# A change to a kernel

A Trainium2 kernel in Tile. Each change is traced through the code before it is run; then its result is given, and at the end why.

## The inputs

From the reference program:

~~~python
D_MODEL = 1024
BATCH = 1
SEQ = 128
DEPTH = 2
DEC_BATCH = 1
DEC_SEQ = 256
PAST_LEN = 128
GRID_W = 64
ATT_HEADS = 8
ATT_KV_HEADS = 2
ATT_GROUP = ATT_HEADS // ATT_KV_HEADS
HEAD_DIM = 64
WINDOW = 128
ATT_BLOCK = 128
ROPE_BASE = 10000.0
GLA_HEADS = 4
GLA_DK = 64
GLA_DV = 128
GLA_RANK = 16
GLA_TAU = 16.0
GLA_CHUNK = 64
POOL_GROUPS = 4
POOL_GROUP_DIM = 128
POOL_WINDOWS = (2, 4, 8, 16)
D_FF = -(-8 * D_MODEL // (3 * 256)) * 256
ATT_Q = ATT_HEADS * HEAD_DIM
ATT_KV = ATT_KV_HEADS * HEAD_DIM
GLA_QK = GLA_HEADS * GLA_DK
GLA_VW = GLA_HEADS * GLA_DV
POOL_W = POOL_GROUPS * POOL_GROUP_DIM
IN_SPLITS = (ATT_Q, ATT_KV, ATT_KV, GLA_QK, GLA_QK, GLA_VW, GLA_VW, GLA_RANK, GLA_RANK, POOL_W, D_MODEL, D_MODEL, D_MODEL)
IN_WIDTH = sum(IN_SPLITS)
EPS = 1e-6
NEG = -1e30
kernel_name = 'hybrid_dit_prefix_ctx_step'
_drawn_inputs = setup_inputs
def setup_inputs(seed: int = 0) -> dict:
    key = jax.random.key(seed)
    ks = jax.random.split(key, 32)
    f32 = jnp.float32
    nrm = lambda k, shape, s: jax.random.normal(k, shape, f32) * s
    gain = lambda k, shape: 1.0 + 0.02 * jax.random.normal(k, shape, f32)
    D = D_MODEL
    return {
        'x_prompt': nrm(ks[0], (BATCH, SEQ, D), 1.0),
        'x_sample': nrm(ks[1], (DEC_BATCH, DEC_SEQ, D), 1.0),
        'c': nrm(ks[2], (DEC_BATCH, D), 1.0),
        'cache_k': nrm(ks[3], (DEC_BATCH, DEPTH, PAST_LEN, ATT_KV_HEADS, HEAD_DIM), 1.0),
        'cache_v': nrm(ks[4], (DEC_BATCH, DEPTH, PAST_LEN, ATT_KV_HEADS, HEAD_DIM), 1.0),
        'state_gla': nrm(ks[5], (DEC_BATCH, DEPTH, 2, GLA_HEADS, GLA_DK, GLA_DV), 1.0),
        'c_ctx': nrm(ks[6], (D,), 1.0),
        'w_in': nrm(ks[7], (DEPTH, D, IN_WIDTH), D ** -0.5),
        'g_qn': gain(ks[8], (DEPTH, HEAD_DIM)),
        'g_kn': gain(ks[9], (DEPTH, HEAD_DIM)),
        'att_sink': nrm(ks[10], (DEPTH, ATT_HEADS), 0.5),
        'w_gate2': nrm(ks[11], (DEPTH, 2, GLA_RANK, GLA_QK), GLA_RANK ** -0.5),
        'b_gate2': nrm(ks[12], (DEPTH, 2, GLA_QK), 0.1),
        'g_gla_out': gain(ks[13], (DEPTH, GLA_DV)),
        'w_pool': nrm(ks[14], (DEPTH, POOL_GROUPS, POOL_GROUP_DIM, POOL_GROUP_DIM), POOL_GROUP_DIM ** -0.5),
        'pool_scale': 1.0 + 0.1 * jax.random.normal(ks[15], (DEPTH, POOL_W), f32),
        'w_br_a': nrm(ks[16], (DEPTH, ATT_Q, D), ATT_Q ** -0.5),
        'w_br_b': nrm(ks[17], (DEPTH, GLA_VW, D), GLA_VW ** -0.5),
        'w_br_c': nrm(ks[18], (DEPTH, POOL_W, D), POOL_W ** -0.5),
        'w_out': nrm(ks[19], (DEPTH, D, D), D ** -0.5),
        'g_norm1': gain(ks[20], (DEPTH, D)),
        'g_norm2': gain(ks[21], (DEPTH, D)),
        'w_mod': nrm(ks[22], (DEPTH, D, 6 * D), D ** -0.5),
        'b_mod': nrm(ks[23], (DEPTH, 6 * D), 0.02),
        'w_ff_gate': nrm(ks[24], (DEPTH, D, D_FF), D ** -0.5),
        'w_ff_up': nrm(ks[25], (DEPTH, D, D_FF), D ** -0.5),
        'w_ff_down': nrm(ks[26], (DEPTH, D_FF, D), D_FF ** -0.5),
    }
def setup_inputs(seed=0):
    import zlib
    import numpy as np
    out = dict(_drawn_inputs(seed))
    spreads = {}
    factors = {'state_gla': 4.734,
     'g_qn': 24.329,
     'att_sink': 64.0,
     'g_gla_out': 7.114,
     'g_norm1': 2.952,
     'g_norm2': 2.8}
    for name, (base, spread) in spreads.items():
        noise = np.random.default_rng([zlib.crc32(name.encode()), seed]).standard_normal(out[name].shape)
        drawn = base * np.exp(spread * noise) if base else spread * noise
        out[name] = __import__('jax').numpy.asarray(drawn.astype(out[name].dtype))
    for name, factor in factors.items():
        out[name] = (out[name] * factor).astype(out[name].dtype)
    return out
~~~

## The kernel

This version passes the check below. Parts that the changes do not touch are left out, as marked.

~~~python
from contextlib import ExitStack
import concourse.bass as bass
import concourse.tile as tile
from concourse import mybir
from concourse._compat import with_exitstack
F32 = mybir.dt.float32
F32R = mybir.dt.float32r
U8 = mybir.dt.uint8
AF = mybir.ActivationFunctionType
ALU = mybir.AluOpType
AX = mybir.AxisListType
D = 1024
KT = D // 128
TC = 128
T = 384
NF = 22
L = 2
EPS = 1e-6
GLA_DV = 128
LEVELS = (128, 64, 32, 16, 8, 4, 2)
SEG = ((0, 128), (128, 384))
# ... lines 22 to 24 left out
class Kern:
# ... lines 26 to 28 left out
        self.sb = pool("sb", 1)
        self.ps = pool("ps", 1, space=bass.MemoryType.PSUM)
# ... lines 31 to 34 left out
        self.raw = {}
# ... lines 36 to 43 left out
        self.fillq = []
        self.accq = []
        self.low = []
# ... lines 47 to 49 left out
        self.modT = {}
        self.modfin = {}
# ... lines 52 to 54 left out
        self.held = []
    def nm(self, s):
        self.nctr += 1
        return f"{s}_{self.nctr}"
    def t(self, tag, shape, dt=F32, bufs=1):
        return self.sb.tile(shape, dt, tag=tag, name=self.nm(tag), bufs=bufs)
    def mid(self, i, shape, dt=F32):
        return self.t(f"m{i}", shape, dt)
    def ev(self):
        return self.t("ev", [128, T], bufs=4)
    def p(self, tag, shape=(128, 512), bufs=1):
        return self.ps.tile(list(shape), F32, tag=tag, name=self.nm(tag), bufs=bufs)
    def pd(self):
        return self.p("d", bufs=3)
    def psa(self, hold=False):
        while self.sa_i % 4 in self.held:
            self.sa_i += 1
        i = self.sa_i % 4
        self.sa_i += 1
        if hold:
            self.held.append(i)
        return self.p(f"s{i}")
# ... lines 77 to 83 left out
    def seg(self, units, fn, ticks=1):
        self.segs.append((units, fn, ticks))
    def run_low(self):
        low, self.low = self.low, []
# ... lines 88 to 137 left out
        for units, fn, ticks in self.segs:
# ... lines 139 to 156 left out
        for _ in range(n):
# ... lines 158 to 164 left out
    def flush(self):
        late, self.late = self.late, []
        self.mark = 0
        for f in late:
            f()
    def join(self, gen):
        self.flush()
        for _ in gen:
            self.flush()
        if gen in self.threads:
            self.threads.remove(gen)
    def mm3(self, ps, u, nk, xs, k0, first, last, col=0, width=128):
# ... lines 177 to 180 left out
        for w, xi in ((h, 0), (h, 1), (l, 0)):
            for k in range(nk):
                nc.tensor.matmul(ps, w[:, k * width + col:k * width + col + 128], xs[xi](k0 + k),
                                 start=first and n == 0, stop=last and n == tot - 1)
                n += 1
# ... lines 186 to 192 stand in the diff
            for ps, u in zip(pss, us):
                h, l = self.wt[u]
                nc.tensor.matmul(ps, h[:, c], xs[0](k), start=k == 0, stop=False)
                nc.tensor.matmul(ps, l[:, c], xs[0](k), start=False, stop=False)
# ... lines 197 to 202 stand in the diff
    def split_out(self, h, l, v):
        self.nc.scalar.activation(h, v, AF.Copy)
        self.late.append(lambda: self.nc.vector.tensor_tensor(l, v, h.bitcast(F32), op=ALU.subtract))
    def head(self):
        nc, a, t = self.nc, self.a, self.t
        ch = self.t("pr", [16, 128], bufs=4)
# ... lines 209 to 219 left out
        self.cst = t("cst", [128, 4])
        for i, v in enumerate((EPS, 1.0, 1.0 / D)):
            nc.vector.memset(self.cst[:, i:i + 1], v)
        self.sc = t("sc", [128, 8, 32])
        nc.vector.memset(self.sc, 0.0)
        self.one = t("one", [128, 128])
        nc.vector.memset(self.one, 1.0)
# ... lines 227 to 230 left out
        for i in (0, 33):
            nc.gpsimd.memset(self.pick[:, i:i + 1], 1.0)
        for i in (0, 34):
# ... lines 234 to 255 stand in the diff
            nc.scalar.activation(junk, self.xraw[c], AF.Square, accum_out=ss[:, c:c + 1])
        for n in range(3):
            self.x_t(n)
        rs = t("rs4", [128, 3])
        self.rsqrt_n(rs, ss, 3, 1.0 / D)
        self.dg0 = self.diag(rs)
    def x_t(self, n):
        nc = self.nc
        ps = self.psa()
# ... lines 265 to 267 left out
    def plan_start(self, rows, row_fn, load_gl):
        nc, a = self.nc, self.a
        st = {}
        w_mod = a["w_mod"][0]
        um, ur = {}, {}
        for n in range(KT + 1):
            if n < KT:
                um[n] = [self.unit(("mod0", n, v), self.w_cols(w_mod, v * D + n * 128), 0,
# ... lines 276 to 300 left out
        def post(n):
            raw = st.pop(n)
            pt = self.psa()
            for v in range(2):
                nc.tensor.transpose(pt[:, v * 128:v * 128 + 128], raw[:, v * 128:v * 128 + 128], self.ident)
            m = self.modT[0]
            ab = m[:, n:n + 9:8, :]
            src = pt[:, 0:256].rearrange("p (v j c) -> p v c j", v=2, j=4)[:, :, 0:2, :]
            nc.vector.tensor_reduce(ab, src, axis=AX.X, op=ALU.add)
            vec = self.vec[0]
            bm = vec[:, V_BMOD + n:V_BMOD + n + 9:8]
            nc.vector.tensor_tensor(ab, ab, bm.unsqueeze(2).to_broadcast([128, 2, 2]), op=ALU.add)
            nc.vector.tensor_scalar(m[:, 8 + n], m[:, 8 + n], 1.0, vec[:, V_N1 + n:V_N1 + n + 1],
                                    op0=ALU.add, op1=ALU.mult)
            self.hn(0, n, 8, 0, self.rs0)()
        self.modfin[0, 0] = self.modfin[0, 1] = iter(())
# ... lines 317 to 349 left out
        for _ in range(8):
# ... lines 351 to 357 left out
        for _ in range(8):
# ... lines 359 to 361 left out
    def prep_vec(self, l, part):
        nc = self.nc
        c0, c1 = ((0, V_N2), (V_N2, NV))[part]
        ps = self.psa()
# ... lines 366 to 373 left out
    def load_vec(self, l):
        nc, a = self.nc, self.a
        rows = lambda x: x.rearrange("(k p) -> k p", p=128)
        v = self.vraw[l, 0] = self.t("pr", [V_N2, 128], bufs=4)
        nc.sync.dma_start(v[V_BMOD:V_BMOD + 48], rows(a["b_mod"][l]))
        nc.sync.dma_start(v[V_N1:V_N1 + 8], rows(a["g_norm1"][l]))
        v = self.vraw[l, 1] = self.t("pr", [NV - V_N2, 128], bufs=4)
        at = lambda i, n=1: v[i - V_N2:i - V_N2 + n]
        q = nc.gpsimd
        q.dma_start(at(V_N2, 8), rows(a["g_norm2"][l]))
        q.dma_start(at(V_PS, 4), rows(a["pool_scale"][l]))
# ... lines 385 to 389 left out
    def mod_vec(self, l, v):
        st = {}
        def step(kt, mid):
# ... lines 393 to 400 stand in the diff
                                     start=kt == 0, stop=kt == KT - 1, tile_position=(0, 32 * j))
                if kt == KT - 1:
                    self.modfin[l, v] = self.spawn(self.mod_fin(l, v, st["ps"]))
            return [self.mod_unit(l, v, kt, mid)], fn, 0
        return [lambda mid, kt=kt: step(kt, mid) for kt in range(KT)]
    def mod_unit(self, l, v, kt, mid=None):
        return self.unit(("mod", l, v, kt), lambda tl: self.nc.sync.dma_start(
            tl, self.a["w_mod"][l][kt * 128:kt * 128 + 128, v * D:v * D + D]), 0, mid)
    def mod_vec_acc(self, l, v):
        st = {}
        def step(kt):
            def fn(u):
                nc = self.nc
                if kt == 0:
                    st["acc"] = [self.t(n, [128, 1024]) for n in ("P", "A")]
                for c, acc in enumerate(st["acc"]):
                    s = self.sc[:, kt, c:c + 1]
                    if kt == 0:
                        nc.vector.tensor_scalar(acc, self.raw[u], s, None, op0=ALU.mult)
                    else:
                        nc.vector.scalar_tensor_tensor(out=acc, in0=self.raw[u], scalar=s, in1=acc,
                                                       op0=ALU.mult, op1=ALU.add)
                if kt == KT - 1:
                    self.modfin[l, v] = self.spawn(fin())
            return [self.mod_unit(l, v, kt)], fn, 0
        def fin():
            yield
            yield
            ps = self.psa()
            for c, acc in enumerate(st["acc"]):
                for j in range(4):
                    self.nc.tensor.matmul(ps[32 * j:32 * j + 32, 0:256], self.pick[:, 32 * c:32 * c + 32],
                                          acc[:, j * 256:j * 256 + 256], start=c == 0, stop=c == 1,
                                          tile_position=(0, 32 * j))
            yield from self.mod_fin(l, v, ps)
        return [lambda kt=kt: step(kt) for kt in range(KT)]
    def filler(self, n=1):
        self.run_later(self.fill_units([None] * n), n)
    def fill_units(self, mids):
        return [self.fillq.pop(0)(m) for m in mids if self.fillq]
    def run_later(self, steps, n):
        for _ in range(min(n, len(steps))):
            self.seg(*steps.pop(0))
    def mod_fin(self, l, v, ps):
# ... lines 445 to 452 stand in the diff
            yield
        pt = self.psa()
        for b in range(2):
            nc.tensor.transpose(pt[:, b * 128:b * 128 + 128], raw[:, b * 128:b * 128 + 128], self.ident)
        m = self.modT[l]
# ... lines 458 to 461 left out
        nc.vector.tensor_tensor(dst, p4[:, :, :, 0:2], bm.unsqueeze(3).to_broadcast([128, 4, 2, 2]), op=ALU.add)
        if v == 1:
            self.scale1(l, 8, V_N1)
        elif v == 4:
            self.scale1(l, 32, V_N2)
        elif v in (2, 5):
            nc.vector.tensor_scalar(m[:, v * 8:v * 8 + 8], m[:, v * 8:v * 8 + 8], 0.5, None, op0=ALU.mult)
    def scale1(self, l, f, vg):
        m = self.modT[l]
        self.nc.vector.scalar_tensor_tensor(
# ... lines 472 to 490 stand in the diff
    def rsqrt_g(self, y, ms, n, scale, shape=lambda v: v):
        nc = self.nc
        r = self.t("rsmall", [128, 2, 48], bufs=1)
        v, t1 = r[:, 0, 0:n], r[:, 1, 0:n]
        nc.scalar.activation(shape(y), ms, AF.Sqrt, bias=self.cst[:, 0:1], scale=scale)
        yield
        nc.vector.tensor_scalar(shape(v), ms, scale, EPS, op0=ALU.mult, op1=ALU.add)
        nc.vector.reciprocal(y, y)
        nc.vector.tensor_tensor(t1, y, y, op=ALU.mult)
        nc.vector.tensor_tensor(t1, t1, v, op=ALU.mult)
        nc.vector.tensor_scalar(t1, t1, -0.5, 1.5, op0=ALU.mult, op1=ALU.add)
# ... lines 502 to 517 stand in the diff
                                     self.ident.unsqueeze(1).to_broadcast([128, 3, 128]),
                                     y.unsqueeze(2).to_broadcast([128, 3, 128]), op=ALU.mult)
        return dg
    def hn(self, l, n, fa, fb, rs):
        nc = self.nc
        m = self.modT[l]
        tmp = self.ev()
        for v, (c0, c1) in enumerate(SEG):
            nc.vector.scalar_tensor_tensor(out=tmp[:, c0:c1], in0=self.x[n][:, c0:c1],
                                           scalar=m[:, fa + n, v:v + 1], in1=rs[:, c0:c1],
                                           op0=ALU.mult, op1=ALU.mult)
        for v, (c0, c1) in enumerate(SEG):
            nc.scalar.activation(self.hh[n][:, c0:c1], tmp[:, c0:c1], AF.Identity, bias=m[:, fb + n, v:v + 1])
# ... lines 531 to 537 stand in the diff
                                               scalar=m[:, fb + n, v:v + 1],
# ... lines 539 to 556 stand in the diff
            nc.vector.scalar_tensor_tensor(out=self.x[n][:, c0:c1], in0=ps[:, c0:c1],
                                           scalar=self.modT[l][:, fg + n, v:v + 1], in1=self.x[n][:, c0:c1],
                                           op0=ALU.mult, op1=ALU.add)
    def gla_gates(self, l, gl, wg):
        nc = self.nc
        P = self.P = self.t("P", [128, 12, 129])
# ... lines 563 to 565 left out
        for q in range(4):
# ... lines 567 to 569 left out
            nc.tensor.matmul(ps, wg[:, q * 128:q * 128 + 128], gl)
            b = self.vec[l][:, V_BG + q:V_BG + q + 1]
            nc.scalar.activation(E[:, q, :], ps, AF.Abs, bias=b)
            nc.vector.tensor_scalar(N[:, q, :], ps, b, 0.0, op0=ALU.add, op1=ALU.min)
            if q % 2:
                nc.scalar.activation(E[:, q - 1:q + 1, :], E[:, q - 1:q + 1, :], AF.Exp, scale=-1.0)
# ... lines 576 to 588 left out
    def gla(self, l, st):
        nc, P = self.nc, self.P
        qk = st["qbkb"]
        qk2 = qk.rearrange("p (s i) t -> p s (i t)", s=2)
        A = self.t("A", [128, 12, 128])
# ... lines 594 to 606 left out
        ps = self.psg()
# ... lines 608 to 613 left out
        def subs(li):
            B = LEVELS[li]
            W = B // 2
# ... lines 617 to 635 left out
        def products(li):
            B = LEVELS[li]
# ... lines 638 to 702 left out
        nc.scalar.activation(Ek, Ek, AF.Exp, scale=1.0 / 16)
# ... lines 704 to 712 left out
        ps = self.psg()
# ... lines 714 to 744 left out
        for i in range(2):
            for c in range(2):
                cs = slice(c * 128, c * 128 + 128)
# ... lines 748 to 752 left out
        nc.scalar.activation(Qi, Qi, AF.Exp, scale=1.0 / 16)
# ... lines 754 to 760 left out
        tmp = self.mid(4, [128, 3, 512])
        rbs = st["rbs"]
        ss = self.t("ss", [128, 12])
        for c in range(3):
            pg = self.psg()
            for h in range(4):
# ... lines 767 to 769 left out
                if c:
                    cs = slice((c - 1) * 128, c * 128)
# ... lines 772 to 783 left out
        rs = self.t("rso", [128, 12])
# ... lines 785 to 794 left out
        for c in range(3):
# ... lines 796 to 798 left out
            cs = slice(c * 128, c * 128 + 128)
# ... lines 800 to 810 left out
        nc.vector.tensor_tensor(dst, src, cs, op=ALU.mult)
# ... lines 812 to 816 left out
        ps = self.psa()
# ... lines 818 to 823 left out
    def attn(self, l, st):
# ... lines 825 to 830 left out
        ps = self.psa()
# ... lines 832 to 840 left out
        ps = self.psa()
# ... lines 842 to 853 left out
        ps = self.psa()
# ... lines 855 to 857 left out
        kn = st["k"]
        nc.vector.tensor_tensor(kn, kn, ps[:, 0:T], op=ALU.mult)
        KA = st["KA"] = self.t("KA", [128, T])
# ... lines 861 to 864 left out
        ps = self.psa()
# ... lines 866 to 882 left out
        def score(u):
            blk, j, v = units[u]
            W = 128 if blk == 0 else 384
            kk = st["k"][:, 0:128] if blk == 0 else st["KA"]
# ... lines 887 to 894 left out
            nm = self.t("nm", [128, 4], bufs=4)
# ... lines 896 to 900 left out
        def expo(u):
            ps, nm, W, r, h = prob[u]
# ... lines 903 to 907 left out
        def scale(u):
            e, nm, W = prob[u]
# ... lines 910 to 912 left out
        def trans(u):
            blk, j, v = units[u]
            nk = 1 if blk == 0 else 3
            e = prob.pop(u)[0]
            if v == 0:
                pTs[u // 2] = self.t("pT", [128, 2, T], bufs=2)
            ps = self.psa()
            for c in range(nk):
                nc.tensor.transpose(ps[:, c * 128:c * 128 + 128], e[:, c * 128:c * 128 + 128], self.ident)
            nc.scalar.activation(pTs[u // 2][:, v, 0:nk * 128], ps[:, 0:nk * 128], AF.Copy)
        def pv(w):
            blk, j, _ = units[2 * w]
            vidx = (0,) if blk == 0 else (1, 2, 3)
            qs = slice(blk * 128, blk * 128 + 128)
            pT = pTs.pop(w)
            ps = self.psa()
            for c in range(len(vidx)):
                for v in range(2):
                    nc.tensor.matmul(ps[64 * v:64 * v + 64, 0:128], vt[:, vidx[c], 64 * v:64 * v + 64],
                                     pT[:, v, c * 128:c * 128 + 128], start=c == 0, stop=c == len(vidx) - 1,
# ... lines 933 to 941 stand in the diff
            if s >= 6 and s % 2 == 0:
                pv((s - 6) // 2)
            if 2 <= s < n + 2:
                scale(s - 2)
# ... lines 946 to 981 left out
    def w_cols(self, w, c0, nk=KT, k0=0, width=128):
# ... lines 983 to 985 left out
    def plan_layer(self, l):
        nc, a = self.nc, self.a
        st = {}
        w_in = a["w_in"][l]
        ucol = lambda key, c0: self.unit((l, key), self.w_cols(w_in, c0))
# ... lines 991 to 993 left out
        def rows(k):
            def dma(tl):
                ks = slice(k * 128, k * 128 + 128)
                nc.sync.dma_start(tl[:, 0:512], w_in[ks, C_QB:C_QB + 512])
            return self.unit((l, "row", k), dma, 512)
        def begin():
            st["misc"] = m = self.mid(7, [128, 1536])
            st["wg"] = wg = m[:, 1024:1536]
            nc.gpsimd.memset(wg, 0.0)
            for g in range(4):
                for d in range(2):
                    r = 32 * g + 16 * d
                    nc.sync.dma_start(wg[r:r + 16, d * 256:d * 256 + 256], a["w_gate2"][l, d])
            st["gl"] = self.t("vf", [128, T])
# ... lines 1008 to 1014 left out
        def row_fn(u, k):
            if k == 0:
                st["z"] = [self.pd() for _ in range(3)] + [
                    self.psa(hold=True), self.psa(hold=True) if l else self.p("m")]
# ... lines 1019 to 1047 stand in the diff
                    self.spawn(self.setup())
                st["gla"] = self.spawn(self.gla_all(l, st))
        if l == 0:
# ... lines 1051 to 1068 stand in the diff
                self.mm3(ps[:, 0:T], u, KT, self.xs, 0, True, True)
                evac(ps[:, 0:T])
            self.seg([ucol(key, c0) if u is None else u], fn)
        self.seg([], begin2, 0)
        for g in range(4):
            def uc_evac(ps, g=g):
                if g == 0:
                    u0 = self.mid(10, [128, 3, 416])
                    u1 = self.mid(11, [128, 3, 416])
                    st["uc"] = [u0[:, 0], u0[:, 1], u0[:, 2], u1[:, 0]]
                    st["pw"] = [u1[:, 1], u1[:, 2]]
                    st["oc"] = (self.mid(4, [128, 4, T], F32R), self.mid(5, [128, 4, T], F32R))
                m = st["uc"][g]
                for c0, c1 in ((0, 8), (136, 152), (408, 416)):
                    nc.gpsimd.memset(m[:, c0:c1], 0.0)
                nc.scalar.activation(m[:, 8:136], ps[:, 0:128], AF.Copy)
                nc.scalar.activation(m[:, 152:408], ps[:, 128:384], AF.Copy)
# ... lines 1086 to 1103 left out
        for j in range(4):
            def q_dma(tl, j=j):
                d3 = tl.rearrange("p (k c) -> p k c", k=KT)
                for v in range(2):
                    c0 = v * 256 + j * 64
                    nc.sync.dma_start(d3[:, :, v * 64:v * 64 + 64],
                                      w_in[:, c0:c0 + 64].rearrange("(k p) c -> p k c", p=128))
            def q_fn(u, j=j):
                ps = self.pd()
                self.mm3(ps[:, 0:T], u, KT, self.xs, 0, True, True)
                sq = self.t("pr", [128, T], bufs=4)
                st.setdefault("qsq", []).append(sq)
                nc.scalar.activation(sq, ps[:, 0:T], AF.Square)
                nc.scalar.activation(st["q"][:, j, :], ps[:, 0:T], AF.Copy,
                                     scale=self.vec[l][:, V_QN:V_QN + 1])
# ... lines 1119 to 1122 left out
        for s in range(4):
            def vb_fn(u, s=s):
                h, lo = self.wt[u]
# ... lines 1126 to 1128 left out
                for z, w in ((0, h), (1, h), (0, lo)):
                    for k in range(2):
                        kk = 2 * s + k
# ... lines 1132 to 1138 left out
                if s == 3:
                    st["vb"] = self.mid(2, [128, 3, 512])
                    for c in range(3):
                        if c == 1:
                            nc.vector.tensor_copy(st["vb"][:, c, :], vps[c])
                        else:
                            nc.scalar.activation(st["vb"][:, c, :], vps[c], AF.Copy)
            self.seg([self.unit((l, "vb", s), self.w_cols(w_in, C_VB, nk=2, k0=2 * s, width=512))], vb_fn)
        for h in range(4):
            def rb_evac(ps, h=h):
                if h == 0:
                    st["rbs"] = self.mid(3, [128, 4, T])
                tt = self.t("tt", [128, T], bufs=2)
                nc.scalar.activation(tt, ps, AF.Tanh, scale=0.5)
                def late():
                    nc.vector.scalar_tensor_tensor(out=st["rbs"][:, (h % 2) * 2 + h // 2, :], in0=tt, scalar=1.0,
                                                   in1=ps, op0=ALU.add, op1=ALU.mult)
# ... lines 1156 to 1163 stand in the diff
                ws = w[:, n2 * 256:n2 * 256 + 256]
                if perm:
                    for v in range(2):
                        nc.sync.dma_start(d3[64 * v:64 * v + 64],
                                          ws[v * 256:v * 256 + 256].rearrange("(j d) c -> d j c", j=4))
                else:
                    nc.sync.dma_start(d3, ws.rearrange("(k p) c -> p k c", p=128))
            return fn
        def branch(name, wname, c_gate, before, xs, perm, finish, last=False):
            for n2 in range(4):
                hold = {}
                def g_fn(u, n2=n2, i=0, hold=hold):
                    ps = self.pd()
                    self.mm3(ps[:, 0:T], u, KT, self.xs, 0, True, True)
                    tt = hold[i] = self.t("tt", [128, T], bufs=2)
                    nc.scalar.activation(tt, ps[:, 0:T], AF.Tanh, scale=0.5)
# ... lines 1180 to 1186 stand in the diff
                    if n2 == 0:
                        before()
                    x2 = xs()
                    h, lo = self.wt[u]
                    ps = [self.pd()[:, 0:T] for i in range(2)]
                    for w, xi in ((h, 0), (h, 1), (lo, 0)):
                        for i in range(2):
                            for k in range(4):
                                nc.tensor.matmul(ps[i], w[:, k * 256 + i * 128:k * 256 + i * 128 + 128], x2[xi](k),
                                                 start=w is h and xi == 0 and k == 0, stop=w is lo and k == 3)
# ... lines 1197 to 1199 left out
                    for i in range(2):
                        finish(2 * n2 + i, hold[i], ps[i])
                    if n2 == 3:
                        st[name + "_done"] = True
                self.seg([ub], b_fn)
        def fin_c(n, tt, ps):
# ... lines 1206 to 1213 left out
        def fin_b(n, tt, ps):
            if n % 4 == 0:
                st.setdefault("mix", {})[n // 4] = (
                    self.mid(4 + n // 4, [128, 4, T], F32R), self.mid(2 + n // 4, [128, 4, T], F32R))
            nc.vector.scalar_tensor_tensor(out=tt, in0=tt, scalar=1.0, in1=ps, op0=ALU.add, op1=ALU.mult)
            nc.vector.tensor_tensor(tt, tt, st["M"][n // 4][:, n % 4, :], op=ALU.add)
            h, lo = st["mix"][n // 4]
            self.split_out(h[:, n % 4, :], lo[:, n % 4, :], tt)
        two = lambda k1, k2=None: (lambda: tuple(
            (lambda k, z=z: st[k1][z][:, k, :]) for z in range(2)))
        def before_c():
            self.join(st["pool"])
        branch("c", "w_br_c", C_GC, before_c, two("oc"), False, fin_c)
        def before_a():
            self.join(st["attn"])
# ... lines 1229 to 1231 left out
        def before_b():
            self.join(st["gla"])
        ob = lambda: tuple((lambda k, z=z: st["ob"][z][:, (k % 2) * 2 + k // 2, :]) for z in range(2))
# ... lines 1235 to 1248 stand in the diff
            out_evac(0, p0[:, 0:T])
            out_evac(1, p1[:, 0:T])
        uo = lambda n: self.unit((l, "wo", n), self.w_cols(a["w_out"][l], n * 128))
        self.seg([uo(0), uo(1)], out_first)
        for n in range(2, KT):
            def o_fn(u, n=n):
                ps = self.pd()
# ... lines 1256 to 1277 stand in the diff
            self.late.append(lambda: nc.vector.scalar_tensor_tensor(
                out=tt, in0=tt, scalar=1.0, in1=pg, op0=ALU.add, op1=ALU.mult))
            return tt
        def act_u(j, tt, pu):
            if j % 4 == 0:
                g = j // 4
                if g < NF // 4:
                    st["u"][g] = (self.mid(2 * g, [128, 4, T], F32R), self.mid(2 * g + 1, [128, 4, T], F32R))
                else:
                    m = self.mid(2 * g, [128, 4, T], F32R)
                    st["u"][g] = (m[:, 0:2], m[:, 2:4])
# ... lines 1289 to 1307 stand in the diff
                    ps = self.pd()
                    self.mm3(ps[:, 0:T], u, KT, self.xs, 0, True, True)
                    hold[0] = act_g(ps[:, 0:T])
                def fu(u, j=j, hold=hold):
                    ps = self.pd()
# ... lines 1313 to 1321 stand in the diff
            for k0, nk in ((0, 8), (8, 7), (15, 7)):
                u = self.unit((l, "fd", n, k0), self.w_cols(a["w_ff_down"][l], n * 128, nk=nk, k0=k0), nk * 128)
                def fn(u, n=n, k0=k0, nk=nk, hold=hold):
                    if k0 == 0:
                        self.flush()
                        hold[0] = self.pd()
# ... lines 1328 to 1335 stand in the diff
                        if final:
                            g_ = self.spawn(self.out_tile(n))
                            if n == KT - 1:
# ... lines 1339 to 1349 stand in the diff
        yield
        y = self.t(f"hh{n}", [128, 3, 128])
        ps = self.psa()
# ... lines 1353 to 1355 left out
        cs = slice(n * 128, n * 128 + 128)
        nc.sync.dma_start(self.o["y_prompt"][0][:, cs], y[:, 0])
        nc.sync.dma_start(self.o["y_sample"][0].rearrange("(c p) d -> p c d", c=2)[:, :, cs], y[:, 1:3])
@with_exitstack
def tile_hybrid_dit_step(ctx: ExitStack, tc: tile.TileContext, a, o):
    k = Kern(ctx, tc, a, o)
# ... lines 1362 to 1374 stand in the diff
        'att_sink', 'w_gate2', 'b_gate2', 'g_gla_out', 'w_pool', 'pool_scale', 'w_br_a', 'w_br_b', 'w_br_c',
        'w_out', 'g_norm1', 'g_norm2', 'w_mod', 'b_mod', 'w_ff_gate', 'w_ff_up', 'w_ff_down']
_OUTS = [('y_prompt', (1, 128, 1024)), ('y_sample', (1, 256, 1024)), ('new_k', (1, 2, 128, 2, 64)),
         ('new_v', (1, 2, 128, 2, 64)), ('new_state_gla', (1, 2, 2, 4, 64, 128))]
def _constants():
# ... lines 1380 to 1393 left out
    for i, B in enumerate((32, 16, 8, 4, 2)):
# ... lines 1395 to 1403 left out
    for g in range(4):
        w = 2 << g
        for c0, n in ((0, 128), (128, 256)):
            tt = np.arange(n)
# ... lines 1408 to 1430 left out
~~~

## The check

Each version is built for the chip and then run in the instruction-level simulator with its race detector on. The run must end, and the outputs must be finite and agree with the reference within bounds. A version can fail by a data race, a semaphore race, a deadlock, NaN or inf, wrong values, a read of memory that it has not written, or a refusal by the build. The simulator fills memory that was never written with NaN and refuses most reads of bytes that still belong to an earlier tile. Tile gives a tile its slot at its first write; tiles of one tag take their slots in the order in which the code first writes them, while other ready work may be reordered; a deadlock over slots is found when the kernel is built.

## Change 1, to the kernel above

~~~diff
--- before.py
+++ after.py
@@ -186,7 +186,7 @@
                 if n == tot // 2:
                     self.tick()
                     self.run_low()
-    def mm_side(self, pss, us, xs):
+    def mm_side(self, pss, us, xs, after=None):
         nc = self.nc
         for k in range(KT):
             c = slice(k * 128, k * 128 + 128)
@@ -197,6 +197,8 @@
             for ps, u in zip(pss, us):
                 h, l = self.wt[u]
                 nc.tensor.matmul(ps, h[:, c], xs[1](k), start=False, stop=k == KT - 1)
+            if after:
+                after(k)
             if k in (3, 7):
                 self.tick()
                 self.run_low()
@@ -234,22 +236,23 @@
             nc.gpsimd.memset(self.one_q[0:64, i:i + 1], 1.0 / 64)
             nc.gpsimd.memset(self.one_q[64:128, i + 1:i + 2], 1.0 / 64)
         self.x = [t(f"x{n}", [128, T]) for n in range(KT)]
-        self.hh = [t(f"hh{n}", [128, T], F32R) for n in range(KT)]
-        self.hl = [t(f"hl{n}", [128, T], F32R) for n in range(KT)]
-        self.xs = (lambda k: self.hh[k], lambda k: self.hl[k])
+        self.hh = [t(f"hh{n}", [128, T + 2], F32R) for n in range(KT)]
+        self.hl = [t(f"hl{n}", [128, T + 2], F32R) for n in range(KT)]
+        self.xs = (lambda k: self.hh[k][:, 0:T], lambda k: self.hl[k][:, 0:T])
+        self.xw = (lambda k: self.hh[k], lambda k: self.hl[k])
         for l in range(L):
             self.modT[l] = t(f"modT{l}", [128, 48, 2])
         ps = self.psa()
         nc.tensor.transpose(ps[:, 0:16], ch, self.ident[0:16, 0:16])
         cT = t("cT", [128, 16])
         nc.vector.tensor_copy(cT, ps[:, 0:16])
-        th = t("cth", [128, 16])
+        th = t("rsmall", [128, 16])
         nc.scalar.activation(th, cT, AF.Tanh, scale=0.5)
         nc.vector.tensor_scalar(cT, cT, 0.5, None, op0=ALU.mult)
         nc.vector.scalar_tensor_tensor(
             out=self.sc[:, :, 0:2], in0=th.rearrange("p (v k) -> p k v", v=2), scalar=1.0,
             in1=cT.rearrange("p (v k) -> p k v", v=2), op0=ALU.add, op1=ALU.mult)
-        ss = t("rs3", [128, 3])
+        ss = t("nm", [128, 3], bufs=4)
         self.load_sqrt()
         for c in range(3):
             junk = self.mid(9, [128, 1024])
@@ -393,8 +396,7 @@
             def fn(u):
                 nc = self.nc
                 if kt == 0:
-                    st["ps"] = self.psa(hold=True) if v == 5 else self.p("m")
-                    st["ps"] = st["ps"][:, 0:256]
+                    st["ps"] = self.p("m")[:, 0:256]
                 for j in range(4):
                     nc.tensor.matmul(st["ps"][32 * j:32 * j + 32], self.sc[:, kt, :],
                                      self.raw[u][:, j * 256:j * 256 + 256],
@@ -445,8 +447,6 @@
         nc = self.nc
         raw = self.t("modraw", [128, 256])
         nc.scalar.activation(raw, ps[:, 0:256], AF.Copy)
-        if v == 5:
-            self.held.clear()
         for _ in range(6):
             yield
         while l not in self.vec:
@@ -472,19 +472,16 @@
             out=m[:, f:f + 8], in0=m[:, f:f + 8], scalar=1.0,
             in1=self.vec[l][:, vg:vg + 8].unsqueeze(2).to_broadcast([128, 8, 2]),
             op0=ALU.add, op1=ALU.mult)
-    def ssq_new(self):
-        return {"acc": self.t("ssq", [128, T])}
     def ssq_add(self, n):
-        nc, s = self.nc, self.ssq
+        nc = self.nc
         if n == 0:
-            nc.scalar.activation(s["acc"], self.x[n], AF.Square)
+            self.ssq = self.t("ssq", [128, T])
+            nc.scalar.activation(self.ssq, self.x[n], AF.Square)
             return
-        sq = self.ev() if n < KT - 1 else self.t("sql", [128, T])
+        sq = self.ev()
         nc.scalar.activation(sq, self.x[n], AF.Square)
-        if n < KT - 1:
-            nc.gpsimd.tensor_tensor(s["acc"], s["acc"], sq, op=ALU.add)
-        else:
-            s["last"] = sq
+        e = nc.gpsimd if n < KT - 1 else nc.vector
+        e.tensor_tensor(self.ssq, self.ssq, sq, op=ALU.add)
     def rsqrt_n(self, y, ms, n, scale):
         for _ in self.rsqrt_g(y, ms, n, scale):
             pass
@@ -502,16 +499,36 @@
         nc.vector.tensor_tensor(y, y, t1, op=ALU.mult)
     def load_sqrt(self):
         self.nc.scalar.activation(self.t("rs4", [128, 3]), self.cst[:, 0:3], AF.Sqrt)
-    def norm_a(self):
-        nc, s = self.nc, self.ssq
-        pm = self.psa()[:, 0:3]
-        for c in range(3):
-            cs = slice(c * 128, c * 128 + 128)
-            nc.tensor.matmul(pm[:, c:c + 1], s["acc"][:, cs], self.cst[:, 2:3], start=True, stop=False)
-            nc.tensor.matmul(pm[:, c:c + 1], s["last"][:, cs], self.cst[:, 2:3], start=False, stop=True)
-        y = self.t("rs3", [128, 3])
-        self.rsqrt_n(y, pm, 3, 1.0)
-        s["dg"] = self.diag(y)
+    def norm(self):
+        nc = self.nc
+        ps = self.psa()[:, 0:T]
+        nc.tensor.matmul(ps, self.one, self.ssq)
+        y = self.t("sql", [128, T])
+        v, t1 = self.ev(), self.ev()
+        nc.scalar.activation(y, ps, AF.Sqrt, bias=self.cst[:, 0:1], scale=1.0 / D)
+        nc.vector.tensor_scalar(v, ps, 1.0 / D, EPS, op0=ALU.mult, op1=ALU.add)
+        nc.vector.reciprocal(y, y)
+        nc.vector.tensor_tensor(t1, y, y, op=ALU.mult)
+        nc.vector.tensor_tensor(t1, t1, v, op=ALU.mult)
+        nc.vector.tensor_scalar(t1, t1, -0.5, 1.5, op0=ALU.mult, op1=ALU.add)
+        nc.vector.tensor_tensor(y, y, t1, op=ALU.mult)
+        return y
+    def pre(self, l, n, fa, fb):
+        nc, m = self.nc, self.modT[l]
+        x, h, lo = self.x[n], self.hh[n], self.hl[n]
+        for v, (c0, c1) in enumerate(SEG):
+            nc.scalar.activation(h[:, c0:c1], x[:, c0:c1], AF.Copy, scale=m[:, fa + n, v:v + 1])
+        nc.scalar.activation(h[:, T:T + 2], m[:, fb + n, :], AF.Copy)
+        for v, (c0, c1) in enumerate(SEG):
+            nc.vector.scalar_tensor_tensor(out=lo[:, c0:c1], in0=x[:, c0:c1], scalar=m[:, fa + n, v:v + 1],
+                                           in1=h[:, c0:c1].bitcast(F32), op0=ALU.mult, op1=ALU.subtract)
+        nc.gpsimd.tensor_tensor(lo[:, T:T + 2], m[:, fb + n, :], h[:, T:T + 2].bitcast(F32), op=ALU.subtract)
+    def post(self, out, ps, rs, bb, scale=1.0):
+        nc = self.nc
+        nc.scalar.activation(bb, ps[:, T:T + 2], AF.Copy, scale=scale)
+        nc.vector.scalar_tensor_tensor(out=out, in0=ps[:, 0:T], scalar=scale, in1=rs, op0=ALU.mult, op1=ALU.mult)
+        for v, (c0, c1) in enumerate(SEG):
+            nc.scalar.activation(out[:, c0:c1], out[:, c0:c1], AF.Identity, bias=bb[:, v:v + 1])
     def diag(self, y):
         dg = self.t("sql", [128, T])
         self.nc.vector.tensor_tensor(dg.rearrange("p (c t) -> p c t", c=3),
@@ -531,7 +548,7 @@
         if n % 2:
             for v, (c0, c1) in enumerate(SEG):
                 nc.scalar.activation(tmp[:, c0:c1], tmp[:, c0:c1], AF.Identity, bias=m[:, fb + n, v:v + 1])
-            nc.gpsimd.tensor_tensor(self.hl[n], tmp, self.hh[n].bitcast(F32), op=ALU.subtract)
+            nc.gpsimd.tensor_tensor(self.hl[n][:, 0:T], tmp, self.hh[n][:, 0:T].bitcast(F32), op=ALU.subtract)
         def low():
             for v, (c0, c1) in enumerate(SEG):
                 nc.vector.scalar_tensor_tensor(out=self.hl[n][:, c0:c1], in0=tmp[:, c0:c1],
@@ -539,18 +556,6 @@
                                                in1=self.hh[n][:, c0:c1].bitcast(F32),
                                                op0=ALU.add, op1=ALU.subtract)
         return lambda: None if n % 2 else low()
-    def norm_b(self, l, fa, fb, now=KT):
-        for v in (fa // 8, fb // 8):
-            self.join(self.modfin[l, v])
-        rs = self.psa(hold=now < KT)[:, 0:T]
-        self.nc.tensor.matmul(rs, self.one, self.ssq["dg"])
-        low = lambda: None
-        for n in range(now):
-            nxt = self.hn(l, n, fa, fb, rs)
-            low()
-            low = nxt
-        low()
-        return rs
     def residual(self, l, n, ps, fg):
         nc = self.nc
         for v, (c0, c1) in enumerate(SEG):
@@ -933,9 +938,10 @@
                                      tile_position=(0, 64 * v))
             self.split_out(oah[:, j, qs], oal[:, j, qs], ps[:, 0:128])
         n = len(units)
+        yield
         for s in range(n + 6):
-            if 3 <= s < n + 3:
-                trans(s - 3)
+            if 4 <= s < n + 4:
+                trans(s - 4)
             if s % 2 and s <= n:
                 expo(s - 1)
                 expo(s)
@@ -1019,29 +1025,46 @@
             if k == KT - 1:
                 st["qbkb"] = self.mid(1, [128, 4, T])
                 st["q"] = self.mid(0, [128, 4, T])
-            if l and k + 3 < KT:
-                self.hn(l, k + 3, 8, 0, st["rs"])()
             h, lo = self.wt[u]
-            if k % 4 == 3:
+            W = T + 2 if l else T
+            if k == 3 or k == (4 if l else 7):
                 ps = st["z"][0]
                 for z, x in enumerate((self.hh, self.hl)):
                     for g in range(4):
-                        kk = k - 3 + g
-                        nc.tensor.matmul(ps[32 * g:32 * g + 32, 0:T], st["glw"][:, kk, :], x[kk].bitcast(F32),
+                        kk = (k > 3) * 4 + g
+                        nc.tensor.matmul(ps[32 * g:32 * g + 32, 0:W], st["glw"][:, kk, :],
+                                         x[kk][:, 0:W].bitcast(F32),
                                          start=kk == g and z == 0, stop=kk > g and z == 1, tile_position=(0, 32 * g))
             if k == KT - 1:
-                nc.scalar.activation(st["gl"], st["z"][0][:, 0:T], AF.Copy)
+                if l:
+                    bb = st["bb"]
+                else:
+                    nc.scalar.activation(st["gl"], st["z"][0][:, 0:T], AF.Copy)
             for i, c in enumerate((2, 3, 0, 1)):
-                ps = st["z"][i + 1][:, 0:T]
+                ps = st["z"][i + 1][:, 0:W]
                 cs = slice(c * 128, c * 128 + 128)
-                nc.tensor.matmul(ps, h[:, cs], self.hh[k], start=k == 0, stop=False)
-                nc.tensor.matmul(ps, h[:, cs], self.hl[k], start=False, stop=False)
-                nc.tensor.matmul(ps, lo[:, cs], self.hh[k], start=False, stop=k == KT - 1)
-                if k == KT - 1:
+                nc.tensor.matmul(ps, h[:, cs], self.hh[k][:, 0:W], start=k == 0, stop=False)
+                nc.tensor.matmul(ps, h[:, cs], self.hl[k][:, 0:W], start=False, stop=False)
+                nc.tensor.matmul(ps, lo[:, cs], self.hh[k][:, 0:W], start=False, stop=k == KT - 1)
+                if k == KT - 1 and l == 0:
                     nc.scalar.activation(st["qbkb"][:, c, :], ps, AF.Copy, scale=0.125 if c < 2 else 1.0)
                 if i == 1:
                     self.tick()
                     self.run_low()
+            if l:
+                if k == 0:
+                    st["rs"] = self.norm()
+                if k == 2:
+                    begin()
+                if k >= 3:
+                    for n in ((0, 1, 2, 3) if k == 3 else (k,)):
+                        self.hn(l, n, 8, 0, st["rs"])()
+                if k == 4:
+                    st["bb"] = bb = self.t("rsmall", [128, 5, 2])
+                    self.post(st["gl"], st["z"][0], st["rs"], bb[:, 4])
+                if k == KT - 1:
+                    for i, c in enumerate((2, 3, 0, 1)):
+                        self.post(st["qbkb"][:, c, :], st["z"][i + 1], st["rs"], bb[:, c], 0.125 if c < 2 else 1.0)
             if k == KT - 1:
                 self.held.clear()
                 if l == 0:
@@ -1051,18 +1074,9 @@
             self.started_fn = begin
             self.plan_start(rows, row_fn, load_gl)
         else:
-            ur = [rows(k) for k in range(3)]
-            steps = self.ahead + self.fill_units([None] * 5)
             self.seg([], load_gl, 0)
-            self.run_later(steps, 3)
-            self.seg([], self.norm_a, 0)
-            self.run_later(steps, 3)
-            self.seg([], begin, 0)
-            self.seg([], lambda: st.update(rs=self.norm_b(l, 8, 0, 3)), 0)
-            self.run_later(steps, 2)
-            ur += [rows(k) for k in range(3, KT)]
             for k in range(KT):
-                self.seg([ur[k]], lambda u, k=k: row_fn(u, k))
+                self.seg([rows(k)], lambda u, k=k: row_fn(u, k))
         def tile_seg(key, c0, evac, u=None):
             def fn(u):
                 ps = self.pd()
@@ -1156,8 +1170,7 @@
                     st["rb_done"] = h == 3
                 self.late.append(late)
             tile_seg(("rb", h), C_RB + h * 128, rb_evac)
-            if h == 3:
-                self.filler()
+            self.filler()
         def br_dma(w, n2, perm):
             def fn(tl):
                 d3 = tl.rearrange("p (k c) -> p k c", k=4)
@@ -1180,7 +1193,7 @@
                 for i in range(2):
                     self.seg([ucol((name, "g", 2 * n2 + i), c_gate + (2 * n2 + i) * 128)],
                              lambda u, i=i, n2=n2, hold=hold: g_fn(u, n2, i, hold))
-                    if i or l == 0 and name != "b":
+                    if name != "b" or n2 < 2:
                         self.filler()
                 ub = self.unit((l, name, "w", n2), br_dma(a[wname][l], n2, perm))
                 def b_fn(u, n2=n2, hold=hold):
@@ -1235,14 +1248,14 @@
         branch("b", "w_br_b", C_GB, before_b, ob, False, fin_b)
         mix = tuple((lambda k, z=z: st["mix"][k // 4][z][:, k % 4, :]) for z in range(2))
         def out_evac(n, ps):
-            if n == 0:
-                self.ssq = self.ssq_new()
             self.residual(l, n, ps, 16)
             self.ssq_add(n)
+            self.pre(l, n, 32, 24)
             if n == 4:
                 self.load_sqrt()
         def out_first(u0, u1):
-            self.join(self.modfin[l, 2])
+            for v in (2, 4, 3):
+                self.join(self.modfin[l, v])
             self.flush()
             p0, p1 = self.pd(), self.pd()
             self.mm_side((p0[:, 0:T], p1[:, 0:T]), (u0, u1), mix)
@@ -1256,22 +1269,12 @@
                 self.mm3(ps[:, 0:T], u, KT, mix, 0, True, True)
                 out_evac(n, ps[:, 0:T])
             self.seg([uo(n)], o_fn)
-            if n == 5:
-                self.ahead = self.fill_units((0, 1, 6, 7, 8, 9, 10, 11))
     def plan_ffn(self, l, final):
         nc, a = self.nc, self.a
         st = {"u": {}}
         ucol = lambda w, j: self.unit((l, w, j), self.w_cols(a[w][l], j * 128))
-        first_units = [ucol("w_ff_gate", 0), ucol("w_ff_up", 0)]
-        gate1 = ucol("w_ff_gate", 1)
-        steps = self.ahead + self.fill_units([None] * 3)
-        self.run_later(steps, 3)
-        self.seg([], self.norm_a, 1)
-        self.run_later(steps, 5)
-        self.seg([], lambda: self.norm_b(l, 32, 24), 0)
         if not final:
             self.seg([], lambda: self.spawn(self.more_vec(l + 1)), 0)
-        self.run_later(steps, 3)
         def act_g(pg):
             tt = self.t("tt", [128, T], bufs=2)
             nc.scalar.activation(tt, pg, AF.Tanh, scale=0.5)
@@ -1289,19 +1292,43 @@
             nc.vector.tensor_tensor(tt, tt, pu, op=ALU.mult)
             h, lo = st["u"][j // 4]
             self.split_out(h[:, j % 4, :], lo[:, j % 4, :], tt)
+        def first(u, i):
+            ps = st[i] = self.pd()
+            def after(k):
+                if i == 0 and k == 4:
+                    st["rs"] = self.norm()
+                if i == 1:
+                    if k == 3:
+                        bb = self.t("rsmall", [128, 2, 2])
+                        st["bb"] = bb
+                        self.hn(l, 0, 32, 24, st["rs"])()
+                        self.post(self_t[0], st[0], st["rs"], bb[:, 0])
+                        for n in (1, 2, 3):
+                            self.hn(l, n, 32, 24, st["rs"])()
+                    if k > 3:
+                        self.hn(l, k, 32, 24, st["rs"])()
+            if i == 0:
+                self_t = st["t"] = None, None
+            if i == 1:
+                self_t = st["t"] = self.t("kn", [128, T]), self.t("KA", [128, T])
+            self.mm_side((ps[:, 0:T + 2],), (u,), self.xw, after)
+        def second(u0, u1):
+            p = [self.pd()[:, 0:T] for _ in range(2)]
+            self.mm_side(p, (u0, u1), self.xs)
+            self.post(st["t"][1], st[1], st["rs"], st["bb"][:, 1])
+            tt = act_g(st["t"][0])
+            self.flush()
+            act_u(0, tt, st["t"][1])
+            tt = act_g(p[0])
+            self.flush()
+            act_u(1, tt, p[1])
         for j in range(NF):
+            ug, uu = ucol("w_ff_gate", j), ucol("w_ff_up", j)
             if j == 0:
-                ug, uu = first_units
-            else:
-                ug = gate1 if j == 1 else ucol("w_ff_gate", j)
-            if j == 0:
-                def fn(u0, u1, j=j):
-                    p = [self.pd()[:, 0:T] for _ in range(2)]
-                    self.mm_side(p, (u0, u1), self.xs)
-                    tt = act_g(p[0])
-                    self.flush()
-                    act_u(j, tt, p[1])
-                self.seg([ug, uu], fn)
+                self.seg([ug], lambda u: first(u, 0))
+                self.seg([uu], lambda u: first(u, 1))
+            elif j == 1:
+                self.seg([ug, uu], second)
             else:
                 hold = {}
                 def fg(u, hold=hold):
@@ -1313,9 +1340,9 @@
                     self.mm3(ps[:, 0:T], u, KT, self.xs, 0, True, True)
                     act_u(j, hold[0], ps[:, 0:T])
                 self.seg([ug], fg)
-                self.seg([ucol("w_ff_up", j)], fu)
-            if not final and j and self.accq:
-                self.seg(*self.accq.pop(0)())
+                self.seg([uu], fu)
+            if j > 1:
+                self.acc_step()
         us = tuple((lambda k, z=z: st["u"][k // 4][z][:, k % 4, :]) for z in range(2))
         for n in range(KT):
             hold = {}
@@ -1328,8 +1355,6 @@
                     ps = hold[0][:, 0:T]
                     self.mm3(ps, u, nk, us, k0, k0 == 0, k0 == 15)
                     if k0 == 15:
-                        if not final and n == 0:
-                            self.ssq = self.ssq_new()
                         if n == 0:
                             self.join(self.modfin[l, 5])
                         self.residual(l, n, ps, 40)
@@ -1339,11 +1364,22 @@
                                 self.join(g_)
                         else:
                             self.ssq_add(n)
+                            st.setdefault("pre", []).append(n)
                             if n == 5:
                                 self.load_sqrt()
+                    if not final and n >= 2 and st["pre"]:
+                        if not st.get("joined"):
+                            st["joined"] = True
+                            for v in range(2):
+                                self.join(self.modfin[l + 1, v])
+                        self.pre(l + 1, st["pre"].pop(0), 8, 0)
                 self.seg([u], fn)
-            if not final and n == 5:
-                self.ahead = self.fill_units((11, "P", "A"))
+                if n == 0:
+                    self.acc_step()
+                    self.acc_step()
+    def acc_step(self):
+        if self.accq:
+            self.seg(*self.accq.pop(0)())
     def out_tile(self, n):
         nc = self.nc
         yield
@@ -1362,13 +1398,16 @@
     k.RAWB, k.HB = 4, 3
     with tc.manual_schedule():
         for l in range(L):
-            for v in range(2, 6):
+            for v in (2, 4, 3):
                 k.fillq += k.mod_vec(l, v)
-            for v in range(2 if l else 0):
-                k.accq += k.mod_vec_acc(l, v)
         for l in range(L):
             k.plan_layer(l)
+            for ll, v in ((l, 5), (l + 1, 1), (l + 1, 0)):
+                if ll < L:
+                    k.accq += k.mod_vec_acc(ll, v)
             k.plan_ffn(l, l + 1 == L)
+            assert not k.accq
+        assert not k.fillq
         k.head()
         k.run()
 _INS = ['x_prompt', 'x_sample', 'c', 'cache_k', 'cache_v', 'state_gla', 'c_ctx', 'w_in', 'g_qn', 'g_kn',
~~~

### Trace

1. Hunks in order.
 - `mm_side` gains a per-k callback.
 - `head`: `hh`/`hl` grow to [128, 386], `xs` slices 0:T, `xw` gives full width; `th` moves to tag "rsmall", `ss` to "nm".
 - `mod_vec` always uses bank "m"; `mod_fin` drops the held clear.
 - `ssq_add` keeps one sum in "ssq".
 - `norm_a`/`norm_b` give way to `norm` (tag "sql"), `pre` and `post`.
 - `attn`: one more `yield`; `trans` lags by 4.
 - `row_fn` at l=1 multiplies unnormalised rows at width 386, calls `norm` at k=0, `begin` at k=2, `hn` from k=3, `post` at 4 and 7, with `bb` in "rsmall".
 - Filler counts change, `ahead` goes, `first`/`second` open the FFN, `acc_step` and `pre` enter the FFN, and v=5 moves to `accq`.

2. Does the algebra hold? `pre` stores h+lo = x·m[fa] in 0:384 and m[fb] in 384:386. The matmul gives W·(x·a) and W·b. `post` forms `ps*scale*rs` and adds `bb = scale*ps[:, T:T+2]` per segment, prompt column 0 and sample column 1. This equals W(x·rs·a + b), scaled. For `gl` the four 32-row partial sums are each scaled and biased, and the sum over row groups stays linear. Values agree.

3. Is `norm` right? `one` is all 1.0, so the matmul broadcasts the column sum over 128 partitions; Sqrt takes scale 1/D and bias EPS. Then reciprocal and one Newton step follow, with v = mean + EPS. `ssq` receives n=0 by Square and 1 to 7 by adds, all written before `norm`. The output is 384 fp32 = 1536 bytes, inside one 2 KiB bank; width 386 is 1544 bytes. Both fit.

4. Who writes the two extra columns before they are read? Layer 0 rows use W=T and `xs` is sliced, so the unwritten columns are untouched there. `first` reads `xw`; `out_evac` calls `pre(l, n, 32, 24)` for n=0..7, after joins of v=2,4,3. Layer 1 rows read W=386; FFN-down `pre` runs at n=2 k0=0 (tile 0), k0=8 (tile 1), k0=15 (tile 2), then at each k0=15 for tiles 3 to 7. All eight exist before row 0.

5. Is any `hh` overwritten by `hn` before its raw reader? In `row_fn`, k=3: the `gl` matmuls read tiles 0..3 first, then rows k=3, then `hn` 0..3. At k=4: `gl` reads kk=4..7, all still raw, then `hn(4)`. At k=7 the row precedes `hn(7)`. For `gl`, start falls at kk=g, z=0, and stop at kk=4+g, z=1; the groups lie in separate quadrants. In `first`, `hn` 0..3 comes after k=3 of i=1, when i=0 is finished; later k follow their own matmul. Emission order is right and the tile dependencies carry the waits.

6. Can slots of "d" (three) deadlock? First writes go st[0], st[1], p[0], p[1]. p[1] reuses st[0]'s slot; st[0] is last read by `post(self_t[0], ...)` at i=1, k=3, which is emitted earlier. The next tile needs st[1], read by `post` in `second`, also earlier. Layer 1 rows take three "d" and two held "s" banks; `norm` finds one of two free banks.

7. "rsmall" has one slot. Layer 1's `bb` lives from k=4 to k=7; `gla_all` is spawned after k=7. The FFN's `bb` lives from `first` to `second`, after attention and gla were joined. In `head`, `th` is consumed by the `sc` write before `rsqrt_n` takes the slot. "sql": each `y` is dead before the next `norm`. No overlap appears.

8. Are all mod steps issued? `fillq` has 2·3·8 = 48. Per layer: rb 4, c 8, a 8, b 4 = 24. The three vectors of a layer thus end in branch b, before `out_first` joins them. The old tallies were 21 + 8 + 3 = 32 per layer, four vectors, so no unseen filler is indicated. `accq` at l=0 holds 24; slots are j=2..21 (20) plus 3·2 at n=0, giving 26. v=5 ends at j=9, (1,1) at j=17, (1,0) after n=0 k0=8; the joins come at n=0 k0=15 and at n=2. Layer 1 needs 8. Both asserts hold.

9. "P"/"A" have one slot, and successive accumulators are safe with the earlier `fin` matmuls emitted first. `fin` yields twice; each j supplies two segments with ticks, the same spacing the earlier (1,0) to (1,1) sequence had: eight steps at one per j. Layer 1's gla tile comes after the join at n=2.

10. v=5 of layer 0 now reads `self.vec[0]` in `mod_fin` after j=9, when `more_vec(1)` may have written `vec[1]`. Do they share a slot? The allocation in `prep_vec` is left out. Previously v=5's last three steps also came after the `more_vec` spawn. That narrows the doubt without closing it.

11. Attention: `trans(s-4)`. `pv` at even s uses units s-6 and s-5, transposed at s-2 and s-1. At the end, with 24 units, unit 23 is transposed at s=27 and `pv(11)` runs at s=28. "pT" keeps two live. The `e` tiles: at odd s, after `trans(s-4)`, live are s-3, s-2, s-1, s, four instead of three. Their tag and count are in left-out lines; four slots suffice. The verdict cannot rest on that unseen line.

12. Operands: `post` reads one PSUM tensor per vector instruction; GpSimd touches only `m`, `h`, `lo` in SBUF, so the Trainium skill's PSUM page, which bars GpSimd from PSUM, is respected. ACT Copy with a [128,1] scale pointer is a listed ACTIVATE operand form. Space: 16 tiles grow by 8 bytes each (more with padding), partly offset by the loss of "cth" and "rs3"; the total cannot be formed.

13. Closures: `self_t` is assigned before `mm_side` calls `after`. `st["t"]` takes "kn"/"KA" after attention is joined. `tt` (two slots) is flushed between uses in `second`.

14. Weighing: no printed line yields a fault. The riskiest new access is the 386-wide read of `hh`/`hl`; the `pre` calls of step 4 close it. Residual doubts are the slot count of `e`, the `vec` tags and the space total. The forecast is a pass.

Verdict before the run: it passes the check (chance of passing: 73 in 100).

### Result

The version passed the check.

## Why change 1 passed

A near version deadlocked:

~~~text
DeadlockException: Deadlock detected!
Tile P_1139_7178 (needed by I-7262, InstMemset from kernel.py::582) is waiting for a slot of tag 'P' of pool 'sb' (bufs=1); all of that tag's slots are held by P_1006_6198.
Tile raw_1159_7297 (needed by I-7298, InstDMACopy from kernel.py::1121) is waiting for a slot of tag 'raw' of pool 'sb' (bufs=4); all of that tag's slots are held by raw_1128_7096, raw_1132_7121, raw_1140_7179, raw_1144_7189.
If the tiles on a line above must be live at the same time, raise bufs= for their tag or give some of them another tag.
  line 1464, in kernel: with _tile.TileContext(nc) as tc:
~~~

From that version to this one:

~~~diff
--- before.py
+++ after.py
@@ -1028,9 +1028,9 @@
             h, lo = self.wt[u]
             W = T + 2 if l else T
-            if k % 4 == 3:
+            if k == 3 or k == (4 if l else 7):
                 ps = st["z"][0]
                 for z, x in enumerate((self.hh, self.hl)):
                     for g in range(4):
-                        kk = k - 3 + g
+                        kk = (k > 3) * 4 + g
                         nc.tensor.matmul(ps[32 * g:32 * g + 32, 0:W], st["glw"][:, kk, :],
                                          x[kk][:, 0:W].bitcast(F32),
@@ -1038,6 +1038,5 @@
             if k == KT - 1:
                 if l:
-                    bb = self.t("rsmall", [128, 5, 2])
-                    self.post(st["gl"], st["z"][0], st["rs"], bb[:, 4])
+                    bb = st["bb"]
                 else:
                     nc.scalar.activation(st["gl"], st["z"][0][:, 0:T], AF.Copy)
@@ -1061,4 +1060,7 @@
                     for n in ((0, 1, 2, 3) if k == 3 else (k,)):
                         self.hn(l, n, 8, 0, st["rs"])()
+                if k == 4:
+                    st["bb"] = bb = self.t("rsmall", [128, 5, 2])
+                    self.post(st["gl"], st["z"][0], st["rs"], bb[:, 4])
                 if k == KT - 1:
                     for i, c in enumerate((2, 3, 0, 1)):
@@ -1399,12 +1401,12 @@
             for v in (2, 4, 3):
                 k.fillq += k.mod_vec(l, v)
-        for l, v in ((0, 5), (1, 1), (1, 0), (1, 5)):
-            k.accq += k.mod_vec_acc(l, v)
         for l in range(L):
             k.plan_layer(l)
-            if l + 1 == L:
-                assert not k.fillq
+            for ll, v in ((l, 5), (l + 1, 1), (l + 1, 0)):
+                if ll < L:
+                    k.accq += k.mod_vec_acc(ll, v)
             k.plan_ffn(l, l + 1 == L)
-        assert not k.accq
+            assert not k.accq
+        assert not k.fillq
         k.head()
         k.run()
~~~

The easiest place to break is the one slot of tag "P". `mod_vec_acc` takes "P" and "A" at its `kt == 0` step and releases them only after the matmuls in `fin`; `gla_gates` takes the same tag through `self.t("P", [128, 12, 129])`. No accumulation may therefore be open when the next layer's gates start.

An FFN offers 26 `acc_step` calls: j = 2 to 21 gives 20, and the three segments of n = 0 give 6. The passing version fills `accq` per layer. Layer 0 gets (0,5), (1,1) and (1,0), which is 24 steps; all are issued, and `assert not k.accq` checks it.

The near version queued (1,5) as well, 32 steps in all, before either layer was planned. The two spare calls in layer 0's FFN issued the first two steps of (1,5), so its accumulators took "P" and "A". Its other six steps stood in layer 1's FFN, behind layer 1's gates. The message fits this: `P_1139_7178`, needed by an InstMemset, waits while `P_1006_6198` holds the only slot. The "raw" line is likely the queue of weight loads backing up behind it.

The rule comes from the message and the code: a one-slot tag must be released by work that is not ordered after its next taker.

On a chip. No chip run of this version is shown, and a pass in the simulator leaves that open.

The trace in hindsight. The forecast was right. Step 8 decided it: 24 steps in `accq` against 26 calls, both asserts met. Step 9 closed the "P" risk only together with that count: `accq` holds no further vector in layer 0's FFN, and layer 1's gla tile follows the joins at n = 2.

Step 8's "21 + 8 + 3 = 32 per layer" holds as a total for the four vectors of each layer, but the 21 is made up differently. Layer 0 drew 1 at the last rb tile and 20 in its branches. Layer 1 drew 3 at the end of layer 0's FFN, 5 in its own opening, 1 at its last rb tile and 12 in its branches.

Step 12 is false in saying that GpSimd touches only `m`, `h` and `lo`: in the changed lines it also reads `tmp` in `hn` and adds `sq` into `self.ssq` in `ssq_add`. Those tiles are in SBUF too, so its conclusion stands.

Steps 10, 11 and 12 left the `vec` slots, the slots of `e` and the space total to unprinted lines. The pass settles all three for the build and the simulator.

To carry over. When queued background work shares a one-slot tag with a later phase, count the issue points before that phase against the steps queued: spare points can open an accumulation whose remaining steps lie beyond the phase that needs the slot.
